# A change to a kernel

A Trainium2 kernel in Tile for eight cores. Each change is traced through the code before it is run; then its result is given, and at the end why.

## The reference

~~~python
import math
import jax, jax.numpy as jnp
from jax import lax
import numpy as np
D_MODEL = 1024
BATCH = 1
SEQ = 512
DEPTH = 1
CHUNK = 64
Q_BLOCK = 128
FOX_HEADS = 8
FOX_HEAD_DIM = 64
FOX_WIDTH = FOX_HEADS * FOX_HEAD_DIM
DIFF_HEADS = 4
DIFF_HALF_DIM = 64
DIFF_HEAD_DIM = 2 * DIFF_HALF_DIM
DIFF_WIDTH = DIFF_HEADS * DIFF_HEAD_DIM
MIX_WIDTH = FOX_WIDTH + DIFF_WIDTH
IN_COLS = 3 * FOX_WIDTH + FOX_HEADS + 3 * DIFF_WIDTH
PEER_HEADS = 8
PEER_N_KEYS = 128
PEER_N_EXPERTS = PEER_N_KEYS * PEER_N_KEYS
PEER_HALF_DIM = 128
PEER_QUERY_DIM = 2 * PEER_HALF_DIM
PEER_TOPK = 16
PEER_TOKEN_BLOCK = 128
RMS_EPS = 1e-6
kernel_name = "hybrid_fox_diffattn_peer_block"
def _rmsnorm(x, g):
    xf = x.astype(jnp.float32)
    y = xf * lax.rsqrt(jnp.mean(xf * xf, axis=-1, keepdims=True) + RMS_EPS)
    return (y * g.astype(jnp.float32)).astype(x.dtype)
def _alibi_slopes(n):
    return jnp.asarray([2.0 ** (-8.0 * (i + 1) / n) for i in range(n)], dtype=jnp.float32)
def _sweep(body, n_blocks):
    out = lax.map(body, jnp.arange(n_blocks))
    nb, b, h, qb, dv = out.shape
    return out.transpose(1, 0, 3, 2, 4).reshape(b, nb * qb, h * dv)
def _forgetting_attention(q, k, v, log_f):
    seq = q.shape[2]
    scale = FOX_HEAD_DIM ** -0.5
    c = jnp.cumsum(log_f, axis=-1)
    key_pos = jnp.arange(seq)
    def body(i):
        start = i * Q_BLOCK
        qb = lax.dynamic_slice_in_dim(q, start, Q_BLOCK, axis=2)
        cq = lax.dynamic_slice_in_dim(c, start, Q_BLOCK, axis=2)
        t = start + jnp.arange(Q_BLOCK)
        logits = (jnp.einsum('bhqd,bhkd->bhqk', qb, k).astype(jnp.float32) * scale
                  + (cq[..., :, None] - c[..., None, :]))
        mask = key_pos[None, :] <= t[:, None]
        p = jax.nn.softmax(jnp.where(mask, logits, -jnp.inf), axis=-1)
        return jnp.einsum('bhqk,bhkd->bhqd', p.astype(v.dtype), v)
    return _sweep(body, seq // Q_BLOCK)
def _differential_attention(q1, k1, q2, k2, v, lam, lambda_init, subln_g):
    seq = q1.shape[2]
    scale = DIFF_HALF_DIM ** -0.5
    slopes = _alibi_slopes(DIFF_HEADS)
    key_pos = jnp.arange(seq)
    def body(i):
        start = i * Q_BLOCK
        q1b = lax.dynamic_slice_in_dim(q1, start, Q_BLOCK, axis=2)
        q2b = lax.dynamic_slice_in_dim(q2, start, Q_BLOCK, axis=2)
        t = start + jnp.arange(Q_BLOCK)
        dist = jnp.abs(t[:, None] - key_pos[None, :]).astype(jnp.float32)
        alibi = -slopes[:, None, None] * dist[None]
        mask = (key_pos[None, :] // CHUNK) <= (t[:, None] // CHUNK)
        l1 = jnp.einsum('bhqd,bhkd->bhqk', q1b, k1).astype(jnp.float32) * scale + alibi
        l2 = jnp.einsum('bhqd,bhkd->bhqk', q2b, k2).astype(jnp.float32) * scale + alibi
        a1 = jax.nn.softmax(jnp.where(mask, l1, -jnp.inf), axis=-1)
        a2 = jax.nn.softmax(jnp.where(mask, l2, -jnp.inf), axis=-1)
        attn = a1 - lam * a2
        o = jnp.einsum('bhqk,bhkd->bhqd', attn.astype(v.dtype), v)
        return _rmsnorm(o, subln_g) * (1.0 - lambda_init)
    return _sweep(body, seq // Q_BLOCK)
def _peer(xn, w_q, sub_keys, u_tab, v_tab):
    b, s, d = xn.shape
    blocks = xn.reshape(-1, PEER_TOKEN_BLOCK, d)
    def body(xb):
        q = (xb @ w_q).reshape(PEER_TOKEN_BLOCK, PEER_HEADS, 2, PEER_HALF_DIM)
        sc = jnp.einsum('thpd,hpkd->thpk', q, sub_keys).astype(jnp.float32)
        s1, i1 = lax.top_k(sc[:, :, 0], PEER_TOPK)
        s2, i2 = lax.top_k(sc[:, :, 1], PEER_TOPK)
        cand = (s1[..., :, None] + s2[..., None, :]).reshape(PEER_TOKEN_BLOCK, PEER_HEADS, -1)
        cidx = (i1[..., :, None] * PEER_N_KEYS + i2[..., None, :]).reshape(PEER_TOKEN_BLOCK, PEER_HEADS, -1)
        top_s, pos = lax.top_k(cand, PEER_TOPK)
        eidx = jnp.take_along_axis(cidx, pos, axis=-1)
        g = jax.nn.softmax(top_s, axis=-1).astype(xb.dtype)
        u_sel = jnp.take(u_tab, eidx, axis=0)
        hid = jax.nn.gelu(jnp.einsum('thkd,td->thk', u_sel, xb), approximate=False) * g
        v_sel = jnp.take(v_tab, eidx, axis=0)
        return jnp.einsum('thk,thkd->td', hid, v_sel)
    return lax.map(body, blocks).reshape(b, s, d)
def setup_float32(seed: int = 0) -> dict:
    key = jax.random.key(0)
    ks = jax.random.split(key, 17)
    f32 = jnp.float32
    n = lambda k, shape, sc: jax.random.normal(k, shape, f32) * sc
    return {
        "x": n(ks[0], (BATCH, SEQ, D_MODEL), 1.0),
        "norm1_g": 1.0 + n(ks[1], (DEPTH, D_MODEL), 0.02),
        "w_in": n(ks[2], (DEPTH, D_MODEL, IN_COLS), D_MODEL ** -0.5),
        "b_f": 2.5 + n(ks[3], (DEPTH, FOX_HEADS), 0.5),
        "lambda_q1": n(ks[4], (DEPTH, DIFF_HALF_DIM), 0.1),
        "lambda_k1": n(ks[5], (DEPTH, DIFF_HALF_DIM), 0.1),
        "lambda_q2": n(ks[6], (DEPTH, DIFF_HALF_DIM), 0.1),
        "lambda_k2": n(ks[7], (DEPTH, DIFF_HALF_DIM), 0.1),
        "subln_g": 1.0 + n(ks[8], (DEPTH, DIFF_HEAD_DIM), 0.02),
        "w_out": n(ks[9], (DEPTH, MIX_WIDTH, D_MODEL), MIX_WIDTH ** -0.5),
        "norm2_g": 1.0 + n(ks[10], (DEPTH, D_MODEL), 0.02),
        "peer_w_q": n(ks[11], (DEPTH, D_MODEL, PEER_HEADS * PEER_QUERY_DIM), D_MODEL ** -0.5),
        "peer_sub_keys": n(ks[12], (DEPTH, PEER_HEADS, 2, PEER_N_KEYS, PEER_HALF_DIM), PEER_HALF_DIM ** -0.5),
        "peer_u": n(ks[13], (DEPTH, PEER_N_EXPERTS, D_MODEL), D_MODEL ** -0.5),
        "peer_v": n(ks[14], (DEPTH, PEER_N_EXPERTS, D_MODEL), 0.5),
        "final_g": 1.0 + n(ks[15], (D_MODEL,), 0.02),
    }
def reference_float32(x, norm1_g, w_in, b_f, lambda_q1, lambda_k1, lambda_q2, lambda_k2,
              subln_g, w_out, norm2_g, peer_w_q, peer_sub_keys, peer_u, peer_v, final_g):
    b, s, _ = x.shape
    split_pts = np.cumsum([FOX_WIDTH, FOX_WIDTH, FOX_WIDTH, FOX_HEADS, DIFF_WIDTH, DIFF_WIDTH])
    h = x
    for layer in range(DEPTH):
        xn = _rmsnorm(h, norm1_g[layer])
        proj = xn @ w_in[layer]
        qa, ka, va, fa, qb, kb, vb = jnp.split(proj, split_pts, axis=-1)
        heads_a = lambda t: t.reshape(b, s, FOX_HEADS, FOX_HEAD_DIM).transpose(0, 2, 1, 3)
        log_f = jax.nn.log_sigmoid((fa + b_f[layer]).astype(jnp.float32)).transpose(0, 2, 1)
        out_a = _forgetting_attention(heads_a(qa), heads_a(ka), heads_a(va), log_f)
        heads_b = lambda t: t.reshape(b, s, DIFF_HEADS, DIFF_HEAD_DIM).transpose(0, 2, 1, 3)
        qb_h, kb_h, vb_h = heads_b(qb), heads_b(kb), heads_b(vb)
        lambda_init = 0.8 - 0.6 * math.exp(-0.3 * layer)
        lam = (jnp.exp(jnp.sum(lambda_q1[layer].astype(jnp.float32) * lambda_k1[layer].astype(jnp.float32)))
               - jnp.exp(jnp.sum(lambda_q2[layer].astype(jnp.float32) * lambda_k2[layer].astype(jnp.float32)))
               + lambda_init)
        out_b = _differential_attention(
            qb_h[..., :DIFF_HALF_DIM], kb_h[..., :DIFF_HALF_DIM],
            qb_h[..., DIFF_HALF_DIM:], kb_h[..., DIFF_HALF_DIM:],
            vb_h, lam, lambda_init, subln_g[layer])
        mixed = jnp.concatenate([out_a, out_b], axis=-1)
        h = h + mixed @ w_out[layer]
        hn = _rmsnorm(h, norm2_g[layer])
        h = h + _peer(hn, peer_w_q[layer], peer_sub_keys[layer], peer_u[layer], peer_v[layer])
    return _rmsnorm(h, final_g)
_drawn_inputs = setup_float32
def setup_float32(seed=0):
    import zlib
    import numpy as np
    out = dict(_drawn_inputs(seed))
    spreads = {}
    factors = {}
    for name, (base, spread) in spreads.items():
        noise = np.random.default_rng([zlib.crc32(name.encode()), seed]).standard_normal(out[name].shape)
        drawn = base * np.exp(spread * noise) if base else spread * noise
        out[name] = __import__('jax').numpy.asarray(drawn.astype(out[name].dtype))
    for name, factor in factors.items():
        out[name] = (out[name] * factor).astype(out[name].dtype)
    return out
def setup_inputs():
    return {k: jnp.asarray(v).astype(jnp.bfloat16) for k, v in setup_float32(0).items()}
def reference(**inputs):
    out = reference_float32(**{k: v.astype(jnp.float32) for k, v in inputs.items()})
    return jax.tree.map(lambda v: v.astype(jnp.bfloat16), out)
~~~

## The kernel

This version passes the check below. Parts that the changes do not touch are left out, as marked.

~~~python
from concourse import mybir
import concourse.bass as bass
import ml_dtypes
import numpy as np
ALU = mybir.AluOpType
AF = mybir.ActivationFunctionType
BF = mybir.dt.bfloat16
F32 = mybir.dt.float32
U32 = mybir.dt.uint32
EPS = 1e-6
BIG = 3e38
NEG = -1e30
ALL = [list(range(8))]
RECTS = ((0, 1, 16), (1, 2, 8), (2, 4, 5), (4, 8, 3), (8, 16, 1))
NCAND = sum((b - a) * n for a, b, n in RECTS)
def input_shard_spec():
    s = ("core_a", "core_b", "hbm")
    return {
        "b_f": (None, s),
        "w_out": (None, None, s),
        "norm2_g": (None, s),
        "peer_w_q": (None, None, s),
        "peer_sub_keys": (None, s, None, None, None),
        "peer_u": (None, s, None),
        "peer_v": (None, s, None),
# ... lines 26 to 33 stand in the diff
    sel = np.zeros((128, 8, 128), np.float32)
    for k in range(8):
# ... lines 36 to 42 stand in the diff
        for tile, off, n in ((par, 0, 256), (3 - par, 256, 512)):
# ... lines 44 to 57 stand in the diff
def _kernel(tc, ins, outs):
    nc = tc.nc
    V, S, T, P = nc.vector, nc.scalar, nc.tensor, nc.gpsimd
    dram = {k: nc.inline_tensor(v, name="c_" + k) for k, v in _consts().items()}
    X = mybir.AxisListType.X
    def exchange(dst, src, pat, rearrange=False, **kw):
        with tc.collective(replica_groups=ALL, shared_outs=[dst], sems=1) as cc:
            kw["rearrange" if rearrange else "repeat"] = pat
            inc = cc.remote_dma_broadcast_einops(dst, src, remote_sem=cc.sems[0], **kw)
            cc.wait_inc(cc.sems[0], inc, acquire=[dst])
    AG = "R p f -> S p R f"
    with tc.sbuf_pool(name="sb", bufs=1) as sb, tc.psum_pool(name="ps", bufs=1) as ps:
        cnt = [0]
        def bank(tag="a", bufs=4, shape=(128, 512), dt=F32):
            cnt[0] += 1
            return ps.tile(list(shape), dt, name=f"ps{cnt[0]}", tag=tag, bufs=bufs)
        def f2(name, shape=(128, 512), dt=F32):
            cnt[0] += 1
            return sb.tile(list(shape), dt, name=f"{name}_{cnt[0]}", tag="f2", bufs=8)
        def big(name):
            return sb.tile([128, 8, 512], BF, name=name, tag="t8", bufs=4)
        def small(name, n, dt=F32, bufs=4):
# ... lines 80 to 89 stand in the diff
        rows = sb.tile([10, 128], BF, name="rows")
        S.dma_start(rows[0:8, :], ins["norm1_g"][0].rearrange("(k p) -> k p", p=128))
        P.dma_start(rows[8:9, :], ins["norm2_g"][0:1, :])
        P.dma_start(rows[9:10, :], ins["subln_g"][0:1, :])
        lamr = sb.tile([1, 4, 64], BF, name="lamr")
        for i, k in enumerate(("lambda_q1", "lambda_k1", "lambda_q2", "lambda_k2")):
            P.dma_start(lamr[:, i, :], ins[k][0:1, :])
        bfr = sb.tile([1, 1], BF, name="bfr")
        P.dma_start(bfr[:], ins["b_f"][0:1, :])
        fg8 = sb.tile([8, 128], BF, name="fg8")
        P.dma_start(fg8[:], ins["final_g"].rearrange("(k p) -> k p", p=128))
        W = sb.tile([128, 8, 577], BF, name="W", tag="w9", bufs=2)
        w = ins["w_in"][0]
        for o, src, n in ((0, pid * 64, 64), (64, pid * 64 + 512, 64), (384, pid * 64 + 1024, 64),
# ... lines 104 to 125 stand in the diff
        V.memset(onef[:], 1.0)
        epst = sb.tile([128, 1], F32, name="epst")
        V.memset(epst[:], EPS)
        pv = V.partition_id()
        iotj = sb.tile([128, 128, 16], BF, name="iotj")
        P.iota(iotj[:], [[1, 128], [0, 16]], base=0, channel_multiplier=0, allow_small_or_imprecise_dtypes=True)
        iotc = sb.tile([128, NCAND, 16], BF, name="iotc")
        P.iota(iotc[:], [[1, NCAND], [0, 16]], base=0, channel_multiplier=0, allow_small_or_imprecise_dtypes=True)
        pt = bank("s", 2)
# ... lines 135 to 142 stand in the diff
        for i in range(2):
            V.tensor_tensor(lj[:, i, :], lamr[:, 2 * i, :], lamr[:, 2 * i + 1, :], ALU.mult)
        V.tensor_reduce(l2[:], lj[:], X, ALU.add)
# ... lines 146 to 208 stand in the diff
            V.tensor_tensor_reduce(out=e[:, 0:n], in0=sp, in1=bias, scale=-0.125, scalar=BIG, op0=ALU.add, op1=ALU.min,
# ... lines 210 to 254 stand in the diff
            for kb in range(nb):
                T.transpose(tp[:, kb, :], pb[:, kb * 128:(kb + 1) * 128], ident)
            pd = sb.tile([128, 4, 128], BF, name=f"pd{s}", tag="pd", bufs=2)
# ... lines 258 to 276 stand in the diff
        ods = sb.tile([128, 256], BF, name="ods")
        S.activation(ods[:], od[:, 0:256], AF.Square)
        ssp = bank()
        T.matmul(ssp[:, 0:256], lhsT=ones[:], rhs=ods[:], start=True, stop=True)
        rsd = f2("rsd", (128, 256))
        rstd_of(rsd[:], ssp[:, 0:256], 1.0 / 128)
        ob = sb.tile([128, 256], BF, name="ob")
# ... lines 284 to 289 stand in the diff
        for r in range(8):
            for s in range(2):
                tile = r % 2 if s == 0 else 3 - r % 2
                T.matmul(hp[:, tile * 128:(tile + 1) * 128], lhsT=wod[:, r // 2, :], rhs=dg[:, r, s * 128:(s + 1) * 128],
                         start=False, stop=(r == 7), skip_group_check=True)
        hs = f2("hs")
        V.tensor_tensor(hs[:], hp[:], xT[:, bass.ds(pv, 1), :].rearrange("p a f -> p (a f)"), ALU.add)
        hg = sb.tile([128, 512], BF, name="hg")
        V.tensor_scalar(hg[:], hs[:], gcol[:, 8:9], None, ALU.mult)
        hsq = sb.tile([128, 512], BF, name="hsq")
        S.activation(hsq[:], hs[:], AF.Square)
        hgT = big("hgT")
        sp2 = bank("s", 2)
        T.matmul(sp2[0:1, :], lhsT=ones[:, 0:1], rhs=hsq[:], start=True, stop=True)
        ssr = f2("ssr", (1, 512))
        S.activation(ssr[:], sp2[0:1, :], AF.Copy)
# ... lines 306 to 316 stand in the diff
        for p in range(2):
            qp = bank()
            qps.append(qp)
            for k in range(8):
                T.matmul(qp[:], lhsT=wq[:, k, p * 128:(p + 1) * 128], rhs=hgT[:, k, :], start=(k == 0), stop=(k == 7))
            if p == 0:
                sp3 = bank("s", 2)
                T.matmul(sp3[:], lhsT=onef[0:8, :], rhs=ssg[:], start=True, stop=True)
                rb2 = f2("rb2")
                rstd_of(rb2[:], sp3[:], 1.0 / 1024)
                hn = sb.tile([128, 512], BF, name="hn")
                V.scalar_tensor_tensor(hn[:], hs[:], gcol[:, 8:9], rb2[:], ALU.mult, ALU.mult)
                hnT = big("hnT")
                exchange(hnT[:], hn[:], AG)
            S.activation(qhi[:, p, :], qp[:], AF.Copy)
            V.tensor_tensor(qlo[:, p, :], qp[:], qhi[:, p, :], ALU.subtract)
        rc2p = bank("g", 2)
        for tt in range(4):
            T.matmul(rc2p[:, tt:tt + 1], lhsT=rb2[0:1, tt * 128:(tt + 1) * 128], rhs=onef[0:1, 0:1], start=True, stop=True)
# ... lines 336 to 343 stand in the diff
            scs.append(sc)
            for h in range(2):
                sl = slice((pair * 2 + h) * 128, (pair * 2 + h + 1) * 128)
                for p in range(2):
                    T.matmul(sc[:, h, p, :], lhsT=qhi[:, p, sl], rhs=skT[:, p * 128:(p + 1) * 128], start=True, stop=False)
                    T.matmul(sc[:, h, p, :], lhsT=qlo[:, p, sl], rhs=skT[:, p * 128:(p + 1) * 128], start=False, stop=True)
        S.preload_act_table_set("gelu_and_others")
        st_ = [dict() for _ in range(4)]
        def route_a(qq):
            d = st_[qq]
            sc = scs[qq // 2][:, qq % 2]
            m = sb.tile([128, 2, 16], F32, name=f"m{qq}", tag="m", bufs=2)
            ix = sb.tile([128, 2, 16], U32, name=f"ix{qq}", tag="ix", bufs=2)
            tmp = sb.tile([128, 2, 128], F32, name=f"tm{qq}", tag="tm", bufs=2)
            for p in range(2):
                V.max(m[:, p, 0:8], sc[:, p, :])
            for p in range(2):
                V.match_replace(tmp[:, p, :], m[:, p, 0:8], sc[:, p, :], -BIG)
# ... lines 362 to 367 left out
            ca = small("ca", NCAND, bufs=2)
            ce = small("ce", NCAND, bufs=2)
            cd = sb.tile([128, 2, 16], F32, name=f"cd{qq}", tag="cd", bufs=2)
            def rects(eng, dst, src):
                o = 0
                for a, b, n in RECTS:
                    eng.tensor_tensor(dst[:, o:o + (b - a) * n].rearrange("p (a n) -> p a n", n=n),
                                      src[:, 0, a:b].unsqueeze(2).to_broadcast([128, b - a, n]),
                                      src[:, 1, 0:n].unsqueeze(1).to_broadcast([128, b - a, n]), ALU.add)
# ... lines 377 to 394 left out
            eq = sb.tile([128, NCAND, 16], BF, name=f"eq{qq}", tag="eqb", bufs=2)
            V.tensor_tensor(eq[:], iotc[:], tf[:].unsqueeze(1).to_broadcast([128, NCAND, 16]), ALU.is_equal)
            ep = sb.tile([128, NCAND, 16], F32, name=f"ep{qq}", tag="eq", bufs=2)
            P.tensor_tensor(ep[:], eq[:], ce[:].unsqueeze(2).to_broadcast([128, NCAND, 16]), ALU.mult)
            z = small("z", 2, bufs=2)
            pk = sb.tile([128, 3, 16], BF, name=f"pk{qq}", tag="pk", bufs=2)
            V.tensor_scalar(dd[:, 2, :], dd[:, 1, :], -1.0, 1.0, ALU.mult, ALU.add)
            V.reciprocal(dd[:, 2, :], dd[:, 2, :])
            V.scalar_tensor_tensor(dd[:, 3, :], dd[:, 1, :], 1.0, dd[:, 2, :], ALU.add, ALU.mult, accum_out=z[:, 0:1])
            V.reciprocal(z[:, 1:2], z[:, 0:1])
            V.tensor_scalar(pk[:, 2, :], dd[:, 3, :], z[:, 1:2], None, ALU.mult)
            d.update(ep=ep, pk=pk)
        def route_b(qq):
            ep, pk = st_[qq]["ep"], st_[qq]["pk"]
            code = small("co", 16, U32, 2)
            with nc.allow_low_precision(reason="one nonzero integer below 2**14 per row"):
                V.tensor_reduce(code[:], ep[:].rearrange("p c k -> p k c"), X, ALU.add)
            ij = sb.tile([128, 2, 16], U32, name=f"ij{qq}", tag="ij", bufs=2)
# ... lines 413 to 415 left out
        def send_routes(qq):
            tp = bank("g", 2, (128, 4, 128), BF)
            T.transpose(tp[0:48, 0, :], st_[qq]["pk"][:].rearrange("p a b -> p (a b)"), ident)
            pkT = sb.tile([48, 128], BF, name=f"pkT{qq}", tag="pkT", bufs=2)
            S.activation(pkT[:], tp[0:48, 0, :], AF.Copy)
            own = sb.tile([128, 3, 16], BF, name=f"own{qq}", tag="own", bufs=2)
            exchange(own[:].rearrange("p a b -> p (a b)"), pkT[:], "R (w k) (S u) -> S (R k) (w u)", True, sizes=dict(u=16, k=16))
            st_[qq]["own"] = own
        def onehots(qq):
            own = st_[qq]["own"]
            def bc(i):
                return own[:, i, :].unsqueeze(1).to_broadcast([128, 128, 16])
            AB = sb.tile([128, 2, 128, 16], BF, name=f"AB{qq}", tag="w9", bufs=2)
            A, B = AB[:, 0], AB[:, 1]
            V.tensor_tensor(A, iotj[:], bc(0), ALU.is_equal)
# ... lines 431 to 450 stand in the diff
            for k in range(8):
                T.matmul(hh[:], lhsT=UT[i // 4][:, k, (i % 4) * 128:(i % 4 + 1) * 128], rhs=hnT[:, k, :], start=(k == 0), stop=(k == 7))
            S.activation(hid[i // 8][:, i % 8, :], hh[:], AF.Gelu)
        def gate_hidden(qq, z):
            gv = st_[qq]["Gr"][:].rearrange("p R (i u) -> p i R u", u=16)
            hv = hid[z][:, :, qq * 128:(qq + 1) * 128].rearrange("p i (R u) -> p i R u", R=8)
            V.tensor_tensor(hv, hv, gv[:, z * 8:(z + 1) * 8], ALU.mult)
# ... lines 458 to 464 stand in the diff
            exchange(hown[:].rearrange("p a b -> p (a b)"), hts[:], "R (S u) f -> S (R u) f", True, sizes=dict(u=16))
            return hown
        def outputs(qq, half):
            sl = slice(qq * 128, (qq + 1) * 128)
            hl = slice(half * 512, (half + 1) * 512)
            if half == 0:
                st_[qq]["os"] = f2("os", (128, 1024), BF)
                st_[qq]["rv"] = f2("rv", (128, 1024), BF)
            osb, rv = st_[qq]["os"], st_[qq]["rv"]
            ov = bank()
            for i in range(16):
                T.matmul(ov[:], lhsT=hid[i // 8][:, i % 8, sl], rhs=Vt[i // 4][:, i % 4, hl], start=(i == 0), stop=(i == 15))
            S.activation(osb[:, hl], ov[:], AF.Copy)
            if qq == 3:
# ... lines 479 to 486 stand in the diff
                T.matmul(pr[:, 0:128], lhsT=sel[:, s, :], rhs=rv[:, s * 128:(s + 1) * 128], start=(s == 0), stop=(s == 7))
            h2 = small("h2", 128, bufs=2)
            V.tensor_tensor(h2[:], pr[:, 0:128], hown[:, qq, :], ALU.add)
# ... lines 490 to 497 stand in the diff
            yg = f2("yg", (128, 1024), BF)
            exchange(yg[:], y[:], "R (s u) d -> S (R u) (s d)", sizes=dict(u=16))
            nc.sync.dma_start(outs[0][0][sl, :], yg[:])
        scores(0)
        scores(1)
        fgp = bank("g", 2)
        T.matmul(fgp[:, 0:128], lhsT=exp8, rhs=fg8[:], start=True, stop=True)
        fgs = sb.tile([128, 128], F32, name="fgs")
        S.activation(fgs[:], fgp[:, 0:128], AF.Copy)
        hown = residual()
        def hid_range(a, b):
            for i in range(a, b):
                hidden(i)
# ... lines 511 to 559 stand in the diff
~~~

## The check

Each version is built for the chip and then run in the instruction-level simulator with its race detector on. The run must end, and the outputs must be finite and agree with the reference within bounds. A version can fail by a data race, a semaphore race, a deadlock, NaN or inf, wrong values, a read of memory that it has not written, or a refusal by the build. The simulator fills memory that was never written with NaN and refuses most reads of bytes that still belong to an earlier tile. Tile gives a tile its slot at its first write; tiles of one tag take their slots in the order in which the code first writes them, while other ready work may be reordered; a deadlock over slots is found when the kernel is built.

## Change 1, to the kernel above

~~~diff
--- before.py
+++ after.py
@@ -26,8 +26,8 @@
     }
 def _consts():
     bf = ml_dtypes.bfloat16
-    t = np.arange(512)
-    tri = np.where(t[None, :] >= np.arange(128)[:, None], -8.0, 0.0).astype(np.float32)
+    t = np.arange(128)
+    tri = np.where(t[None, :] >= t[:, None], -8.0, 0.0).astype(np.float32)
     neg = np.where(np.arange(128)[None, :] > np.arange(128)[:, None], NEG, 0.0).astype(bf)
     u = np.arange(128) % 16
     s = np.arange(128) // 16
@@ -36,7 +36,7 @@
         for p in range(128):
             sel[p, k, 16 * k + p % 16] = 1.0
     exp8 = (s[None, :] == np.arange(8)[:, None]).astype(bf)
-    dbias = np.zeros((8, 128, 768), np.float32)
+    dbias = np.zeros((8, 128, 768), np.float16)
     for r in range(8):
         head, par = r // 2, r % 2
         slope = 2.0 ** (-2 * (head + 1))
@@ -44,14 +44,13 @@
             q = tile * 128 + np.arange(128)[:, None]
             k = np.arange(n)[None, :]
             b = -8.0 * slope * np.abs(q - k)
-            dbias[r, :, off:off + n] = np.where(k // 64 <= q // 64, b, NEG)
+            dbias[r, :, off:off + n] = np.where(k // 64 <= q // 64, b, -60000.0)
     m2 = (u[:, None] == u[None, :]).astype(np.float32) / 1024.0
     cb = np.zeros((128, 384), bf)
     cb[:, 0:128] = np.eye(128)
     cb[:, 128:256] = neg
     cb[0:8, 256:384] = exp8
-    cf = np.concatenate([tri, np.eye(128, dtype=np.float32), m2], axis=1).astype(np.float32)
-    return dict(cb=cb, cf=cf, sel=sel.astype(bf), dbias=dbias)
+    return dict(cb=cb, tri=tri, m2=m2, sel=sel.astype(bf), dbias=dbias)
 def kernel(tc, ins, outs):
     with tc.manual_schedule():
         _kernel(tc, ins, outs)
@@ -80,10 +79,10 @@
             cnt[0] += 1
             return sb.tile([128, n], dt, name=f"{name}_{cnt[0]}", tag=name, bufs=bufs)
         S.preload_act_table_set("natural_log_exp_and_others")
+        xT = big("xT")
+        for tt in range(2):
+            nc.sync.dma_start(xT[:, :, tt * 256:(tt + 1) * 256], ins["x"][0][tt * 256:(tt + 1) * 256, :], transpose=True)
         pid = nc.sync.partition_id()
-        xT = big("xT")
-        for tt in range(4):
-            nc.sync.dma_start(xT[:, :, tt * 128:(tt + 1) * 128], ins["x"][0][tt * 128:(tt + 1) * 128, :], transpose=True)
         cb = sb.tile([128, 384], BF, name="cb")
         S.dma_start(cb[:], dram["cb"][:, :])
         ident, neg, exp8 = cb[:, 0:128], cb[:, 128:256], cb[0:8, 256:384]
@@ -104,22 +103,39 @@
                           (448, (pid // 2) * 128 + 2568, 128), (576, pid + 1536, 1),
                           (256, (pid // 2) * 128 + 2056, 128), (128, (pid // 2) * 128 + 1544, 128)):
             nc.sync.dma_start(W[:, :, o:o + n], w[:, bass.ds(src, n)].rearrange("(k p) c -> p k c", p=128))
-        cf = sb.tile([128, 768], F32, name="cf")
-        nc.sync.dma_start(cf[:], dram["cf"][:, :])
-        tri, identf, m2 = cf[:, 0:512], cf[:, 512:640], cf[:, 640:768]
-        dbias = sb.tile([128, 768], F32, name="dbias", tag="eq", bufs=2)
+        tri = sb.tile([128, 128], F32, name="tri")
+        nc.sync.dma_start(tri[:], dram["tri"][:, :])
+        dbias = sb.tile([128, 768], mybir.dt.float16, name="dbias", tag="eqb", bufs=2)
         nc.sync.dma_start(dbias[:], dram["dbias"][bass.ds(pid, 1)].rearrange("a p f -> (a p) f"))
+        dmask = sb.tile([128, 768], F32, name="dmask", tag="eq", bufs=2)
+        def widen_bias():
+            P.tensor_scalar(dmask[:], dbias[:], -50000.0, NEG, ALU.is_le, ALU.mult)
+            P.tensor_tensor(dmask[:], dmask[:], dbias[:], ALU.add)
+        wof = sb.tile([64, 8, 128], BF, name="wof")
+        nc.sync.dma_start(wof[:], ins["w_out"][0][0:512, :].rearrange("(h p) c -> p h c", p=64))
+        wod = sb.tile([128, 4, 128], BF, name="wod")
+        nc.sync.dma_start(wod[:], ins["w_out"][0][512:1024, :].rearrange("(h p) c -> p h c", p=128))
         skT = sb.tile([128, 256], BF, name="skT")
         nc.sync.dma_start(skT[:], ins["peer_sub_keys"][0, 0].rearrange("a k c -> (a k) c"), transpose=True)
         UT = [sb.tile([128, 8, 512], BF, name=f"UT{r}", tag="uv", bufs=5) for r in range(4)]
         for r in range(4):
             nc.sync.dma_start(UT[r][:], ins["peer_u"][0][r * 512:(r + 1) * 512, :], transpose=True)
-        wof = sb.tile([64, 8, 128], BF, name="wof")
-        nc.sync.dma_start(wof[:], ins["w_out"][0][0:512, :].rearrange("(h p) c -> p h c", p=64))
-        wod = sb.tile([128, 4, 128], BF, name="wod")
-        nc.sync.dma_start(wod[:], ins["w_out"][0][512:1024, :].rearrange("(h p) c -> p h c", p=128))
         wq = sb.tile([128, 8, 256], BF, name="wq")
-        nc.sync.dma_start(wq[:], ins["peer_w_q"][0].rearrange("(k p) c -> p k c", p=128))
+        def load_wq():
+            V.memset(wq[:, :, 0:1], 0.0)
+            nc.sync.dma_start(wq[:], ins["peer_w_q"][0].rearrange("(k p) c -> p k c", p=128))
+        sel = sb.tile([128, 8, 128], BF, name="sel")
+        m2 = sb.tile([128, 128], F32, name="m2")
+        Vt = [sb.tile([128, 4, 1024], BF, name=f"Vt{r}", tag="uv", bufs=5) for r in range(4)]
+        def load_v(r):
+            if r == 0:
+                V.memset(Vt[0][:, :, 0:1], 0.0)
+            for j in range(4):
+                i = r * 4 + j
+                nc.sync.dma_start(Vt[r][:, j, :], ins["peer_v"][0][i * 128:(i + 1) * 128, :])
+            if r == 0:
+                nc.sync.dma_start(sel[:], dram["sel"][:, :, :])
+                nc.sync.dma_start(m2[:], dram["m2"][:, :])
         ones = sb.tile([128, 128], BF, name="ones")
         V.memset(ones[:], 1.0)
         onef = sb.tile([128, 128], F32, name="onef")
@@ -135,8 +151,44 @@
         T.matmul(pt[:, 0:10], lhsT=rows[:], rhs=ident[0:10, 0:10], start=True, stop=True)
         gcol = sb.tile([128, 10], F32, name="gcol")
         V.tensor_copy(gcol[:], pt[:, 0:10])
-        sgcol = sb.tile([128, 1], F32, name="sgcol")
-        V.tensor_scalar(sgcol[:], gcol[:, 9:10], 1.0 - 0.2, None, ALU.mult)
+        junk = bank("g", 2)
+        def keep_warm(n):
+            for _ in range(n):
+                T.matmul(junk[:], lhsT=ones[:], rhs=warm[:], start=True, stop=True)
+        warm = sb.tile([128, 512], BF, name="warm")
+        V.memset(warm[:], 0.0)
+        def rstd_of(out, src, scale):
+            S.activation(out, src, AF.Ln, bias=epst[0:out.shape[0], :], scale=scale)
+            S.activation(out, out, AF.Exp, scale=-0.5)
+        sq = big("sq")
+        rbp = bank("s", 2)
+        rb = f2("rb")
+        xg = big("xg")
+        keep_warm(10)
+        for tt in range(2):
+            sl = slice(tt * 256, (tt + 1) * 256)
+            V.tensor_tensor(sq[:, :, sl], xT[:, :, sl], xT[:, :, sl], ALU.mult)
+            for k in range(8):
+                T.matmul(rbp[:, sl], lhsT=ones[:], rhs=sq[:, k, sl], start=(k == 0), stop=(k == 7))
+        for k in range(8):
+            if k % 3 == 2:
+                S.activation(xg[:, k, :], xT[:, k, :], AF.Copy, scale=gcol[:, k:k + 1])
+            else:
+                V.tensor_scalar(xg[:, k, :], xT[:, k, :], gcol[:, k:k + 1], None, ALU.mult)
+        rstd_of(rb[:], rbp[:], 1.0 / 1024)
+        identf = sb.tile([128, 128], F32, name="identf")
+        pqk = bank()
+        for k in range(8):
+            T.matmul(pqk[:], lhsT=W[:, k, 0:128], rhs=xg[:, k, :], start=(k == 0), stop=(k == 7))
+        rcp = bank("g", 2)
+        for tt in range(4):
+            T.matmul(rcp[:, tt:tt + 1], lhsT=rb[0:1, tt * 128:(tt + 1) * 128], rhs=onef[0:1, 0:1], start=True, stop=True)
+        rc = sb.tile([128, 4], F32, name="rc")
+        V.tensor_copy(rc[:], rcp[:, 0:4])
+        qT = sb.tile([64, 512], BF, name="qT")
+        kT = sb.tile([64, 512], BF, name="kT")
+        V.tensor_tensor(qT[:], pqk[0:64, :], rb[0:64, :], ALU.mult)
+        V.tensor_tensor(kT[:], pqk[64:128, :], rb[64:128, :], ALU.mult)
         lv = sb.tile([1, 2], F32, name="lv")
         lj = sb.tile([1, 2, 64], F32, name="lj")
         l2 = sb.tile([1, 2], F32, name="l2")
@@ -146,63 +198,53 @@
         S.activation(l2[:], l2[:], AF.Exp)
         V.scalar_tensor_tensor(lv[:, 0:1], l2[:, 0:1], 0.8 - 0.6, l2[:, 1:2], ALU.add, ALU.subtract)
         V.tensor_copy(lv[:, 1:2], bfr[:])
-        def rstd_of(out, src, scale):
-            S.activation(out, src, AF.Ln, bias=epst[0:out.shape[0], :], scale=scale)
-            S.activation(out, out, AF.Exp, scale=-0.5)
-        sq = big("sq")
-        rbp = bank("s", 2)
-        rb = f2("rb")
-        for tt in range(4):
-            sl = slice(tt * 128, (tt + 1) * 128)
-            V.tensor_tensor(sq[:, :, sl], xT[:, :, sl], xT[:, :, sl], ALU.mult)
-            for k in range(8):
-                T.matmul(rbp[:, sl], lhsT=ones[:], rhs=sq[:, k, sl], start=(k == 0), stop=(k == 7))
-        xg = big("xg")
-        for k in range(8):
-            if k % 3 == 2:
-                S.activation(xg[:, k, :], xT[:, k, :], AF.Copy, scale=gcol[:, k:k + 1])
-            else:
-                V.tensor_scalar(xg[:, k, :], xT[:, k, :], gcol[:, k:k + 1], None, ALU.mult)
-        rstd_of(rb[:], rbp[:], 1.0 / 1024)
-        pqk = bank()
-        for k in range(8):
-            T.matmul(pqk[:], lhsT=W[:, k, 0:128], rhs=xg[:, k, :], start=(k == 0), stop=(k == 7))
-        rcp = bank("g", 2)
-        T.matmul(rcp[:, 4:6], lhsT=onef[0:1, :], rhs=lv[:], start=True, stop=True)
-        for tt in range(4):
-            T.matmul(rcp[:, tt:tt + 1], lhsT=rb[0:1, tt * 128:(tt + 1) * 128], rhs=onef[0:1, 0:1], start=True, stop=True)
-        rc = sb.tile([128, 6], F32, name="rc")
-        V.tensor_copy(rc[:], rcp[:, 0:6])
-        lam, bfc = rc[:, 4:5], rc[:, 5:6]
-        qT = sb.tile([64, 512], BF, name="qT")
-        kT = sb.tile([64, 512], BF, name="kT")
-        V.tensor_tensor(qT[:], pqk[0:64, :], rb[0:64, :], ALU.mult)
-        V.tensor_tensor(kT[:], pqk[64:128, :], rb[64:128, :], ALU.mult)
-        vv = sb.tile([128, 4, 192], BF, name="vv")
+        sgcol = sb.tile([128, 1], F32, name="sgcol")
+        V.tensor_scalar(sgcol[:], gcol[:, 9:10], 1.0 - 0.2, None, ALU.mult)
+        vv = sb.tile([128, 4, 256], BF, name="vv")
+        V.memset(vv[:, :, 192:256], 1.0)
         zf = sb.tile([128, 4], F32, name="zf")
+        lvp = bank("g", 2)
+        lvb = sb.tile([128, 2], F32, name="lvb")
+        lam, bfc = lvb[:, 0:1], lvb[:, 1:2]
         for tt in range(4):
             pvf = bank()
             for k in range(8):
                 T.matmul(pvf[:, 0:193], lhsT=xg[:, k, tt * 128:(tt + 1) * 128], rhs=W[:, k, 384:577], start=(k == 0), stop=(k == 7))
-            S.activation(vv[:, tt, :], pvf[:, 0:192], AF.Copy, scale=rc[:, tt:tt + 1])
+            if tt == 0:
+                T.matmul(lvp[:, 0:2], lhsT=onef[0:1, :], rhs=lv[:], start=True, stop=True)
+                V.tensor_copy(lvb[:], lvp[:, 0:2])
             V.tensor_scalar(zf[:, tt:tt + 1], pvf[:, 192:193], rc[:, tt:tt + 1], bfc, ALU.mult, ALU.add)
+            S.activation(vv[:, tt, 0:192], pvf[:, 0:192], AF.Copy, scale=rc[:, tt:tt + 1])
         az = sb.tile([128, 4], F32, name="az")
         V.scalar_tensor_tensor(az[:], zf[:], -1.0, zf[:], ALU.mult, ALU.max)
         S.activation(az[:], az[:], AF.Exp, scale=-1.0)
         S.activation(az[:], az[:], AF.Ln, bias=1.0)
-        lf = sb.tile([128, 4], F32, name="lf")
-        V.scalar_tensor_tensor(lf[:], zf[:], 0.0, az[:], ALU.min, ALU.subtract)
+        lf = sb.tile([128, 7], F32, name="lf")
+        V.scalar_tensor_tensor(lf[:, 0:4], zf[:], 0.0, az[:], ALU.min, ALU.subtract)
+        V.tensor_scalar(lf[:, 4:5], lf[:, 0:1], -8.0, None, ALU.mult)
+        for i in (1, 2):
+            V.scalar_tensor_tensor(lf[:, 4 + i:5 + i], lf[:, i:i + 1], -8.0, lf[:, 3 + i:4 + i], ALU.mult, ALU.add)
         pdk = bank()
         for k in range(8):
             T.matmul(pdk[:], lhsT=W[:, k, 256:384], rhs=xg[:, k, :], start=(k == 0), stop=(k == 7))
-        kd = sb.tile([128, 512], BF, name="kd")
+        pdq = bank()
+        for k in range(8):
+            T.matmul(pdq[:], lhsT=W[:, k, 128:256], rhs=xg[:, k, :], start=(k == 0), stop=(k == 7))
         cp = bank("s", 2)
         for tt in range(4):
-            T.matmul(cp[:, tt * 128:512], lhsT=lf[:, tt:tt + 1].to_broadcast([128, 128]), rhs=tri[:, 0:512 - tt * 128],
-                     start=(tt == 0), stop=(tt == 3), skip_group_check=True)
+            sl = slice(tt * 128, (tt + 1) * 128)
+            T.matmul(cp[:, sl], lhsT=lf[:, tt:tt + 1].to_broadcast([128, 128]), rhs=tri[:], start=True, stop=(tt == 0))
+            if tt:
+                T.matmul(cp[:, sl], lhsT=lf[:, 3 + tt:4 + tt].to_broadcast([128, 128]), rhs=onef[:], start=False, stop=True)
+        kd = sb.tile([128, 512], BF, name="kd")
+        qd = sb.tile([128, 2, 128], BF, name="qd")
+        sl0 = (pv % 2) * 128
+        sl1 = 384 - (pv % 2) * 128
         gate = f2("gate")
+        V.tensor_tensor(kd[:], pdk[:], rb[:], ALU.mult)
+        V.tensor_tensor(qd[:, 0, :], pdq[:, bass.ds(sl0, 128)], rb[:, bass.ds(sl0, 128)], ALU.mult)
+        V.tensor_tensor(qd[:, 1, :], pdq[:, bass.ds(sl1, 128)], rb[:, bass.ds(sl1, 128)], ALU.mult)
         V.tensor_copy(gate[:], cp[:])
-        V.tensor_tensor(kd[:], pdk[:], rb[:], ALU.mult)
         def softmax_exp(sp, bias, n, name):
             e = f2("e" + name)
             st = small("st", 4, bufs=8)
@@ -210,45 +252,46 @@
                                    accum_out=st[:, 0:1])
             S.activation(e[:, 0:n], e[:, 0:n], AF.Exp, scale=-1.0, bias=st[:, 0:1], accum_out=st[:, 1:2])
             return e, st
+        widen_bias()
         pT = sb.tile([128, 4, 512], BF, name="pT", tag="Gs", bufs=2)
         fes = []
+        sps = []
         for tt in range(4):
             n = (tt + 1) * 128
             sp = bank()
             T.matmul(sp[:, 0:n], lhsT=qT[:, tt * 128:n], rhs=kT[:, 0:n], start=True, stop=False, skip_group_check=True)
             T.matmul(sp[:, tt * 128:n], lhsT=ident, rhs=neg, start=False, stop=True, skip_group_check=True)
-            fes.append(softmax_exp(sp[:, 0:n], gate[:, 0:n], n, f"f{tt}"))
-        pdq = bank("s", 2)
-        for k in range(8):
-            T.matmul(pdq[:], lhsT=W[:, k, 128:256], rhs=xg[:, k, :], start=(k == 0), stop=(k == 7))
-        qd = sb.tile([128, 2, 128], BF, name="qd")
-        sl0 = (pv % 2) * 128
-        sl1 = 384 - (pv % 2) * 128
-        V.tensor_tensor(qd[:, 0, :], pdq[:, bass.ds(sl0, 128)], rb[:, bass.ds(sl0, 128)], ALU.mult)
-        V.tensor_tensor(qd[:, 1, :], pdq[:, bass.ds(sl1, 128)], rb[:, bass.ds(sl1, 128)], ALU.mult)
-        def fox_norm(tt):
-            e, st = fes[tt]
+            sps.append(sp)
+        dsp = {}
+        for s_, n, tag in ((1, 512, "s"), (0, 256, "g")):
+            for c in range(2):
+                dsp[s_, c] = bank(tag, 2)
+                T.matmul(dsp[s_, c][:, 0:n], lhsT=qd[c * 64:(c + 1) * 64, s_, :], rhs=kd[c * 64:(c + 1) * 64, 0:n], start=True, stop=True)
+        for tt in range(4):
             n = (tt + 1) * 128
-            V.reciprocal(st[:, 2:3], st[:, 1:2])
-            pb = small("pb", 512, BF, 3)
-            V.tensor_scalar(pb[:, 0:n], e[:, 0:n], st[:, 2:3], None, ALU.mult)
-            tp = bank("g", 2, (128, 4, 128), BF)
+            e = f2(f"ef{tt}")
+            st = small("st", 4, bufs=8)
+            V.tensor_tensor_reduce(out=e[:, 0:n], in0=sps[tt][:, 0:n], in1=gate[:, 0:n], scale=-0.125, scalar=BIG, op0=ALU.add, op1=ALU.min,
+                                   accum_out=st[:, 0:1])
+            pb = small("pb", 512, BF, 4)
+            S.activation(pb[:, 0:n], e[:, 0:n], AF.Exp, scale=-1.0, bias=st[:, 0:1])
+            fes.append(pb)
+        dfs = {}
+        for s_, n, off in ((1, 512, 256), (0, 256, 0)):
+            for c in range(2):
+                dfs[s_, c] = softmax_exp(dsp[s_, c][:, 0:n], dmask[:, off:off + n], n, f"d{s_}{c}")
+        def fox_transpose(tt):
+            tp = bank("a", 4, (128, 4, 128), BF)
             for kb in range(tt + 1):
-                T.transpose(tp[:, kb, :], pb[:, kb * 128:(kb + 1) * 128], ident)
-            S.activation(pT[:, 0:tt + 1, tt * 128:n], tp[:, 0:tt + 1, :], AF.Copy)
-        dfs = {}
-        def diff_scores(s, n, off):
-            for c in range(2):
-                sp = bank()
-                T.matmul(sp[:, 0:n], lhsT=qd[c * 64:(c + 1) * 64, s, :], rhs=kd[c * 64:(c + 1) * 64, 0:n], start=True, stop=True)
-                dfs[s, c] = softmax_exp(sp[:, 0:n], dbias[:, off:off + n], n, f"d{s}{c}")
+                T.transpose(tp[:, kb, :], fes[tt][:, kb * 128:(kb + 1) * 128], ident)
+            V.tensor_copy(pT[:, 0:tt + 1, tt * 128:(tt + 1) * 128], tp[:, 0:tt + 1, :])
         def diff_combine(s, n):
             (e1, s1), (e2, s2) = dfs[s, 0], dfs[s, 1]
             V.reciprocal(s1[:, 2:3], s1[:, 1:2])
             V.reciprocal(s2[:, 2:3], s2[:, 1:2])
             V.tensor_tensor(s2[:, 3:4], s2[:, 2:3], lam, ALU.mult)
             V.tensor_scalar(e2[:, 0:n], e2[:, 0:n], s2[:, 3:4], None, ALU.mult)
-            pb = small("pb", 512, BF, 3)
+            pb = small("pb", 512, BF, 4)
             V.scalar_tensor_tensor(pb[:, 0:n], e1[:, 0:n], s1[:, 2:3], e2[:, 0:n], ALU.mult, ALU.subtract)
             nb = n // 128
             tp = bank("g", 2, (128, 4, 128), BF)
@@ -258,19 +301,21 @@
             S.activation(pd[:, 0:nb, :], tp[:, 0:nb, :], AF.Copy)
             for kb in range(nb):
                 T.matmul(od[:, s * 128:(s + 1) * 128], lhsT=vv[:, kb, 64:192], rhs=pd[:, kb, :], start=(kb == 0), stop=(kb == nb - 1))
-        for tt in range(3):
-            fox_norm(tt)
-        diff_scores(1, 512, 256)
-        fox_norm(3)
-        diff_scores(0, 256, 0)
-        op = bank("s", 2)
+        for tt in range(4):
+            fox_transpose(tt)
+        op, oz = bank(), bank()
         for kb in range(4):
             T.matmul(op[0:64, kb * 128:512], lhsT=vv[:, kb, 0:64], rhs=pT[:, kb, kb * 128:512], start=(kb == 0), stop=(kb == 3),
                      skip_group_check=True)
+            T.matmul(oz[0:64, kb * 128:512], lhsT=vv[:, kb, 192:256], rhs=pT[:, kb, kb * 128:512], start=(kb == 0), stop=(kb == 3),
+                     skip_group_check=True)
         oa = sb.tile([64, 512], BF, name="oa")
-        V.tensor_copy(oa[:], op[0:64, :])
+        ozs = f2("ozs")
+        V.reciprocal(ozs[0:64, :], oz[0:64, :])
+        V.tensor_tensor(oa[:], op[0:64, :], ozs[0:64, :], ALU.mult)
         fg = big("foxg")
         exchange(fg[0:64], oa[:], AG)
+        load_wq()
         od = bank("s", 2)
         diff_combine(1, 512)
         diff_combine(0, 256)
@@ -284,6 +329,7 @@
         V.scalar_tensor_tensor(ob[:], od[:, 0:256], sgcol[:, 0:1], rsd[:], ALU.mult, ALU.mult)
         dg = sb.tile([128, 8, 256], BF, name="dg", tag="Gr", bufs=4)
         exchange(dg[:], ob[:], AG)
+        V.tensor_copy(identf[:], ident)
         hp = bank()
         for r in range(8):
             T.matmul(hp[:], lhsT=wof[:, r, :], rhs=fg[0:64, r, :], start=(r == 0), stop=False, skip_group_check=True)
@@ -306,11 +352,6 @@
         ssg = f2("ssg", (8, 512))
         exchange(hgT[:], hg[:], AG)
         exchange(ssg[:], ssr[:], "R p f -> S (R p) f")
-        Vt = [sb.tile([128, 4, 1024], BF, name=f"Vt{r}", tag="uv", bufs=5) for r in range(4)]
-        def load_v(r):
-            for j in range(4):
-                i = r * 4 + j
-                nc.sync.dma_start(Vt[r][:, j, :], ins["peer_v"][0][i * 128:(i + 1) * 128, :])
         qhi = sb.tile([128, 2, 512], BF, name="qhi")
         qlo = sb.tile([128, 2, 512], BF, name="qlo")
         qps = []
@@ -336,8 +377,6 @@
         rc2 = sb.tile([128, 4], F32, name="rc2")
         V.tensor_scalar(rc2[:], rc2p[:, 0:4], 0.5, None, ALU.mult)
         load_v(0)
-        sel = sb.tile([128, 8, 128], BF, name="sel")
-        nc.sync.dma_start(sel[:], dram["sel"][:, :, :])
         scs = []
         def scores(pair):
             sc = bank("s", 2, (128, 2, 2, 128))
@@ -431,20 +470,20 @@
             V.tensor_tensor(B, iotj[:], bc(1), ALU.is_equal)
             V.tensor_tensor(A, A, bc(2), ALU.mult)
             st_[qq]["AB"] = (A, B)
-        def gates(qq):
+        def gates(qq, cs):
             A, B = st_[qq]["AB"]
-            Gs = sb.tile([128, 128, 16], BF, name=f"Gs{qq}", tag="Gs", bufs=2)
-            for c in range(4):
+            if 0 in cs:
+                st_[qq]["Gs"] = sb.tile([128, 128, 16], BF, name=f"Gs{qq}", tag="Gs", bufs=2)
+            Gs = st_[qq]["Gs"]
+            for c in cs:
                 gp = bank("g", 2, (128, 4, 128))
                 for u in range(4):
                     T.matmul(gp[:, u, :], lhsT=B[:, :, c * 4 + u], rhs=A[:, :, c * 4 + u], start=True, stop=True)
-                if c % 2 == 0:
-                    S.activation(Gs[:, :, c * 4:(c + 1) * 4], gp[:].rearrange("p u i -> p i u"), AF.Copy)
-                else:
-                    V.tensor_copy(Gs[:, :, c * 4:(c + 1) * 4], gp[:].rearrange("p u i -> p i u"))
-            Gr = sb.tile([128, 8, 256], BF, name=f"Gr{qq}", tag="Gr", bufs=4)
-            exchange(Gr[:], Gs[:].rearrange("p (c i) u -> p c (i u)", c=8), "R p S f -> S p R f", True)
-            st_[qq]["Gr"] = Gr
+                S.activation(Gs[:, :, c * 4:(c + 1) * 4], gp[:].rearrange("p u i -> p i u"), AF.Copy)
+            if 3 in cs:
+                Gr = sb.tile([128, 8, 256], BF, name=f"Gr{qq}", tag="Gr", bufs=4)
+                exchange(Gr[:], Gs[:].rearrange("p (c i) u -> p c (i u)", c=8), "R p S f -> S p R f", True)
+                st_[qq]["Gr"] = Gr
         hid = [big("hid0"), big("hid1")]
         def hidden(i):
             hh = bank()
@@ -458,7 +497,7 @@
         def residual():
             htp = bank()
             for qq in range(4):
-                T.transpose(htp[:, qq * 128:(qq + 1) * 128], hs[:, qq * 128:(qq + 1) * 128], identf)
+                T.transpose(htp[:, qq * 128:(qq + 1) * 128], hs[:, qq * 128:(qq + 1) * 128], identf[:])
             hts = f2("hts")
             S.activation(hts[:], htp[:], AF.Copy)
             hown = sb.tile([128, 4, 128], F32, name="hown")
@@ -479,8 +518,7 @@
                 exchange(rv[:, hl], osb[:, hl], "R (S u) d -> S (R u) d", True, sizes=dict(u=16))
             elif half == 1:
                 exchange(rv[:], osb[:], "R (S u) d -> S (R u) d", True, sizes=dict(u=16))
-        def finish(qq):
-            sl = slice(qq * 128, (qq + 1) * 128)
+        def finish_a(qq):
             rv = st_[qq]["rv"]
             pr = bank("s", 2)
             for s in range(8):
@@ -490,8 +528,12 @@
             s2 = small("s2", 2, bufs=2)
             jk = small("jk", 128, bufs=2)
             S.activation(jk[:], h2[:], AF.Square, accum_out=s2[:, 0:1])
+            st_[qq].update(h2=h2, s2=s2)
+        def finish_b(qq):
+            sl = slice(qq * 128, (qq + 1) * 128)
+            h2, s2 = st_[qq]["h2"], st_[qq]["s2"]
             pm = bank("s", 2)
-            T.matmul(pm[:, 0:1], lhsT=m2, rhs=s2[:, 0:1], start=True, stop=True)
+            T.matmul(pm[:, 0:1], lhsT=m2[:], rhs=s2[:, 0:1], start=True, stop=True)
             rstd_of(s2[:, 1:2], pm[:, 0:1], 1.0)
             y = small("y", 128, BF, 2)
             V.scalar_tensor_tensor(y[:], h2[:], s2[:, 1:2], fgs[:], ALU.mult, ALU.mult)
@@ -511,49 +553,59 @@
                 if i in (3, 7, 11):
                     load_v(i // 4 + 1)
         route_a(0)
-        hid_range(0, 4)
+        hid_range(0, 5)
         route_b(0)
         send_routes(0)
         route_a(1)
-        hid_range(4, 7)
+        hid_range(5, 8)
         route_b(1)
+        onehots(0)
+        hid_range(8, 9)
         send_routes(1)
-        onehots(0)
-        hid_range(7, 9)
-        gates(0)
+        gates(0, (0, 1))
+        hid_range(9, 10)
+        gates(0, (2, 3))
         route_a(2)
-        hid_range(9, 12)
+        hid_range(10, 13)
         route_b(2)
+        gate_hidden(0, 0)
+        onehots(1)
         send_routes(2)
-        onehots(1)
-        gate_hidden(0, 0)
-        hid_range(12, 14)
-        gates(1)
+        hid_range(13, 14)
+        gates(1, (0, 1))
+        hid_range(14, 15)
+        gates(1, (2, 3))
         route_a(3)
-        hid_range(14, 16)
+        hid_range(15, 16)
+        gate_hidden(0, 1)
+        S.preload_act_table_set("natural_log_exp_and_others")
         route_b(3)
-        S.preload_act_table_set("natural_log_exp_and_others")
-        send_routes(3)
-        gate_hidden(0, 1)
         onehots(2)
         outputs(0, 0)
-        gates(2)
+        send_routes(3)
         for z in range(2):
             gate_hidden(1, z)
+        gates(2, (0, 1))
+        outputs(0, 1)
+        gates(2, (2, 3))
         onehots(3)
-        outputs(0, 1)
-        gates(3)
         outputs(1, 0)
-        finish(0)
+        gates(3, (0, 1))
         for z in range(2):
             gate_hidden(2, z)
         outputs(1, 1)
+        finish_a(0)
+        gates(3, (2, 3))
         outputs(2, 0)
-        finish(1)
+        finish_b(0)
         for z in range(2):
             gate_hidden(3, z)
         outputs(2, 1)
+        finish_a(1)
         outputs(3, 0)
-        finish(2)
+        finish_b(1)
+        finish_a(2)
         outputs(3, 1)
-        finish(3)
+        finish_b(2)
+        finish_a(3)
+        finish_b(3)
~~~

### Trace

1. Hunks in order.
- Consts: `tri` becomes 128x128; `dbias` becomes float16 with -60000 for masked entries; `cf` is split into `tri`, `m2` and an on-chip `identf`.
- `xT`: two 256-row transposing DMAs.
- Loads: `dbias` moves to tag "eqb", new `dmask` in "eq", `widen_bias`, `load_wq` and `load_v` with memsets, `sel`/`m2` loaded late.
- Front: `junk` and `warm`; `rb`, `rc`, `qT`, `kT` come earlier; `lvp`/`lvb` replace columns 4:6 of `rcp`.
- `vv` grows to 256 columns; `lf` to 7; `cp` is built per block.
- Fox softmax: unnormalised `pb` plus a ones-matmul into `oz`; PSUM tags reassigned.
- Tail: `gates` split by chunks, `finish` split in two, calls reordered.

2. Bias values. Slopes are 1/4, 1/16, 1/64, 1/256, so `b` is -2, -0.5, -0.125 or -0.03125 times a distance of at most 511. Each is an integer below 2048 times a power of two, hence exact in float16. Does the mask survive? `is_le` against -50000 gives 1 for -60000, times `NEG` gives -1e30, and the second Pool instruction adds -60000; the smallest real bias is -1022, giving 0. Both Pool operands are in SBUF and each core handles its own partitions. `softmax_exp` reads `dmask` after `widen_bias()` in code order. The values match the old ones.

3. Tag sizes. NCAND = 16+8+10+12+8 = 54. "eqb" holds 54*16*2 = 1728 bytes, `dbias` needs 1536; "eq" holds 3456, `dmask` needs 3072. Known growth: `warm` 1024, `pb` 1024, `vv` 512, less 1536 from splitting `cf`, about 1 KiB. The whole sum cannot be formed from the printed lines, but the large tiles leave several KiB.

4. Is any name read before it is written? `warm` is memset before `keep_warm(10)`. `identf` is written by `V.tensor_copy(identf[:], ident)` before `residual()`. `m2` and `sel` are loaded in `load_v(0)`, ahead of `finish_a`. `lvb` is copied at tt=0 before `zf` reads `bfc`. `vv[:, :, 192:256]` is memset while the activations write only 0:192. In `load_wq` and `load_v(0)` the memsets touch bytes the later DMA overwrites; these are recorded write-after-write dependencies, and the DMAs cover the full tiles.

5. Cumulative gate. `lf[4] = -8 lf0`, `lf[5] = -8 lf1 + lf4`, `lf[6] = -8 lf2 + lf5`. For tt=0 only the triangle is written. For tt=1 the triangle starts, then `lf[:, 4:5]` against `onef` adds the previous block; tt=3 uses `lf[:, 6:7]`, all three previous blocks. The question is whether `start=True` at tt=1 spoils block 0, since the Trainium skill's PSUM page says a first matmul clears written bits over the whole bank. Only bits clear, not data, and block 0 receives no later accumulation. Each second matmul immediately follows its own start. `gate` equals the old cumsum.

6. Fox normalisation. `pb` holds exp(row minus maximum), at most 1. `fox_transpose(tt)` fills `pT[:, 0:tt+1, tt*128:(tt+1)*128]`; for kb=0 the matmuls read columns 0:512, for kb=3 columns 384:512, all written. `oz` sums the same bfloat16 weights through 64 ones columns, so every one of its 64 partitions holds the denominator, which includes weights near 1. `op` and `oz` sit in separate banks, so their starts cannot clear one another. `V.tensor_tensor(oa[:], op[0:64, :], ozs[0:64, :], ...)` has one PSUM input, as VectorE requires. This is algebraically the old result.

7. PSUM slots. Tag "a": pqk a0, pvf0..2 a1..a3, pvf3 a0, pdk a1, pdq a2, sps0..3 at a3, a0, a1, a2, then fox transposes a3, a0, a1, a2, op a3, oz a0. Could sps2 on a1 wait for something later? `kd` reads pdk earlier in code; sps3 needs pdq, read by `qd` earlier. The transposes need the four reductions, all earlier. Tag "s": pt, rbp, cp s0, dsp[1,0] s1, dsp[1,1] s0 after `V.tensor_copy(gate[:], cp[:])`, od s1. Tag "g": junk g0, rcp g1, lvp g0, dsp[0,0] g1, dsp[0,1] g0. Every release precedes its claim, so no cycle forms.

8. SBUF slots. "f2" with 8: rb, gate, ef0..3, ed10, ed11; ed00 takes rb (last read by `qd`). ed01, ozs, rsd, hs, ssr then take gate (last read at tt=3) and ef0..3, whose readers are done. Later os0, rv0, os1, rv1, os2, yg0, rv2, os3, rv3, yg1: by rv1 `hs` is free after the residual, and by yg1 rv0 is free after `finish_a(0)`. "st" has 8 tiles for 8 slots. "pb" with 4: the first combine claims fes[0] after its transpose.

9. Reordered tail. `own` has two slots: own2 needs `onehots(0)`, own3 needs `onehots(1)`; both are called earlier. AB0 takes the spare "w9" slot, AB1 takes W's, AB2 follows `gates(0, (2, 3))`, AB3 follows `gates(1, (2, 3))`. Gs2 follows the exchange of Gs0, and Gr3 takes `dg`'s slot. `pk2` comes after `send_routes(0)`, `pk3` after `send_routes(1)`.

10. Data order in the tail. `gate_hidden(0, 0)` comes after hidden 0..7 and after Gr0; `gate_hidden(0, 1)` after hidden 15. Each `outputs(q, 0)` follows both `gate_hidden(q, z)`: q=1 after the loop, q=2 after its loop, q=3 last. Vt1..3 are loaded after hidden 3, 7, 11, when UT0..2 are finished. `finish_a(0)` follows `outputs(0, 1)`; the a/b pairs never keep more than two `h2` tiles live.

11. Transposes near remote writes. The skill's hang page warns of transposes overlapping remote traffic. The UT transposes are issued before the first exchange here as before, and Tile serializes them against local sends; incoming writes from another core are not visibly closed by a line, a residual risk on silicon.

12. Route interiors are partly left out; the changed lines do not alter them. The riskiest new accesses are the reused PSUM slots around `dsp` and `op`/`oz`, closed by the earlier reads in step 7. No fault was found, so a pass is expected, with some doubt left to unseen lines.

Verdict before the run: it passes the check (chance of passing: 86 in 100).

### Result

The version passed the check.

## Why change 1 passed

A near version produced NaN or inf:

~~~text
concourse.bass_interp.WorkerFailure: Worker process crashed during simulation: 1 (exit code 1), 2 (exit code 1), 3 (exit code 1), 4 (exit code 1), 5 (exit code 1), 6 (exit code 1), 7 (exit code 1), 8 (exit code 1)
Worker 1 raised bass_rust.NonfiniteError: c_dbias has 24576 nonfinite elements, 25%
(The other workers' errors are in this exception's `raised`, and on stderr.)
~~~

From that version to this one:

~~~diff
--- before.py
+++ after.py
@@ -45,5 +45,5 @@
             k = np.arange(n)[None, :]
             b = -8.0 * slope * np.abs(q - k)
-            dbias[r, :, off:off + n] = np.where(k // 64 <= q // 64, b, -np.inf)
+            dbias[r, :, off:off + n] = np.where(k // 64 <= q // 64, b, -60000.0)
     m2 = (u[:, None] == u[None, :]).astype(np.float32) / 1024.0
     cb = np.zeros((128, 384), bf)
@@ -108,4 +108,8 @@
         dbias = sb.tile([128, 768], mybir.dt.float16, name="dbias", tag="eqb", bufs=2)
         nc.sync.dma_start(dbias[:], dram["dbias"][bass.ds(pid, 1)].rearrange("a p f -> (a p) f"))
+        dmask = sb.tile([128, 768], F32, name="dmask", tag="eq", bufs=2)
+        def widen_bias():
+            P.tensor_scalar(dmask[:], dbias[:], -50000.0, NEG, ALU.is_le, ALU.mult)
+            P.tensor_tensor(dmask[:], dmask[:], dbias[:], ALU.add)
         wof = sb.tile([64, 8, 128], BF, name="wof")
         nc.sync.dma_start(wof[:], ins["w_out"][0][0:512, :].rearrange("(h p) c -> p h c", p=64))
@@ -249,4 +253,5 @@
             S.activation(e[:, 0:n], e[:, 0:n], AF.Exp, scale=-1.0, bias=st[:, 0:1], accum_out=st[:, 1:2])
             return e, st
+        widen_bias()
         pT = sb.tile([128, 4, 512], BF, name="pT", tag="Gs", bufs=2)
         fes = []
@@ -275,5 +280,5 @@
         for s_, n, off in ((1, 512, 256), (0, 256, 0)):
             for c in range(2):
-                dfs[s_, c] = softmax_exp(dsp[s_, c][:, 0:n], dbias[:, off:off + n], n, f"d{s_}{c}")
+                dfs[s_, c] = softmax_exp(dsp[s_, c][:, 0:n], dmask[:, off:off + n], n, f"d{s_}{c}")
         def fox_transpose(tt):
             tp = bank("a", 4, (128, 4, 128), BF)
~~~

The place most likely to break was the mask once `dbias` became float16. A masked entry must be finite in the constant itself and still vanish after the softmax. `np.where(k // 64 <= q // 64, b, -60000.0)` gives a value float16 can hold. `widen_bias()` then rebuilds the old size in float32: `is_le` against -50000.0 yields 1, times `NEG` is -1e30, and the second Pool instruction adds -60000, which changes nothing that matters. Real biases reach only -8 × 0.25 × 511 = -1022, so they get 0 and pass through unchanged. `softmax_exp` reads `dmask`, not `dbias`.

The near version stored `-np.inf` there, and its run stopped on the constant: "c_dbias has 24576 nonfinite elements, 25%". The code accounts for the count. With tiles 0 and 3, the masked entries in 128 × 768 are 20480 + 4096 = 24576; with tiles 1 and 2 they are 4096 + 20480 = 24576. Over all eight slices of the constant that is 196608 of 786432, also 25%. One core's 98304 elements at 25% give 24576, so the message counts one core's slice.

The trace in hindsight. The forecast was right. Step 2 decided it: -60000 is masked, -1022 is not, and the widened mask is read. Step 3's claim that large tiles "leave several KiB" was a guess, since the sum cannot be formed; the passing build shows that the tiles fit, not by how much. Step 12 rested on left-out route lines. The build also settles the slot order of steps 7 to 9. Step 11's doubt, transposes beside incoming remote writes, stays open: a simulator pass does not settle the chip.

To carry over. When a constant mask is narrowed to float16, check that the stored sentinel is finite, that real values stay clear of the threshold that restores the mask, and that every reader takes the widened tile.
